# A change to a kernel

A Trainium2 kernel in Tile for eight cores. Each change is traced through the code before it is run; then its result is given, and at the end why.

## The inputs

From the reference program:

~~~python
D_MODEL = 1024
BATCH = 1
SEQ = 1024
DEPTH = 1
CHUNK = 64
MEM_LEN = 256
CONV_DIM = D_MODEL
CONV_WIDTH = 3
SB_HEADS = 16
SB_HEAD_DIM = 64
SB_DIM = SB_HEADS * SB_HEAD_DIM
SB_BLOCK = 128
X_HEADS = 4
X_HEAD_DIM = 256
X_DIM = X_HEADS * X_HEAD_DIM
N_BRANCH = 3
D_FF = 4 * D_MODEL
EPS = 1e-6
IN_SPLITS = [CONV_DIM, CONV_DIM, CONV_DIM, SB_DIM, SB_DIM, SB_DIM, X_DIM, N_BRANCH * D_MODEL]
IN_COLS = int(sum(IN_SPLITS))
kernel_name = "hybrid_conv_stickbreaking_memxattn_block"
_drawn_inputs = setup_float32
def setup_float32(seed: int = 0) -> dict:
    key = jax.random.key(0)
    ks = jax.random.split(key, 20)
    f32 = jnp.float32
    def nrm(k, shape, fan_in):
        return jax.random.normal(k, shape, f32) * (fan_in ** -0.5)
    def gain(k, shape):
        return 1.0 + 0.02 * jax.random.normal(k, shape, f32)
    L = DEPTH
    return {
        "x": jax.random.normal(ks[0], (BATCH, SEQ, D_MODEL), f32),
        "mem": jax.random.normal(ks[1], (BATCH, MEM_LEN, D_MODEL), f32),
        "g_mix": gain(ks[2], (L, D_MODEL)),
        "g_mem": gain(ks[3], (L, D_MODEL)),
        "w_in": nrm(ks[4], (L, D_MODEL, IN_COLS), D_MODEL),
        "conv_w": nrm(ks[5], (L, CONV_WIDTH, CONV_DIM), CONV_WIDTH),
        "w_conv_out": nrm(ks[6], (L, CONV_DIM, D_MODEL), CONV_DIM),
        "w_sb_out": nrm(ks[7], (L, SB_DIM, D_MODEL), SB_DIM),
        "q_norm_g": gain(ks[8], (L, X_HEAD_DIM)),
        "k_norm_g": gain(ks[9], (L, X_HEAD_DIM)),
        "w_mem_kv": nrm(ks[10], (L, D_MODEL, 2 * X_DIM), D_MODEL),
        "w_x_out": nrm(ks[11], (L, X_DIM, D_MODEL), X_DIM),
        "w_out": nrm(ks[12], (L, D_MODEL, D_MODEL), D_MODEL),
        "g_mlp": gain(ks[13], (L, D_MODEL)),
        "w_up": nrm(ks[14], (L, D_MODEL, D_FF), D_MODEL),
        "w_down": nrm(ks[15], (L, D_FF, D_MODEL), D_FF),
    }
def setup_float32(seed=0):
    import zlib
    import numpy as np
    out = dict(_drawn_inputs(seed))
    spreads = {}
    factors = {'g_mix': 2.896, 'g_mem': 8.0, 'q_norm_g': 8.0, 'k_norm_g': 8.0, 'g_mlp': 12.154}
    for name, (base, spread) in spreads.items():
        noise = np.random.default_rng([zlib.crc32(name.encode()), seed]).standard_normal(out[name].shape)
        drawn = base * np.exp(spread * noise) if base else spread * noise
        out[name] = __import__('jax').numpy.asarray(drawn.astype(out[name].dtype))
    for name, factor in factors.items():
        out[name] = (out[name] * factor).astype(out[name].dtype)
    return out
def setup_inputs():
    return {k: jnp.asarray(v).astype(jnp.bfloat16) for k, v in setup_float32(0).items()}
~~~

## The kernel

This version passes the check below.

~~~python
import concourse.bass as bass
import concourse.tile as tile
from concourse import mybir
from concourse.masks import make_identity
from concourse.kernels.custom_comms.mesh import (
    tile_mesh_allgather_device,
    tile_mesh_alltoall_device,
)
BF = mybir.dt.bfloat16
F16 = mybir.dt.float16
F32 = mybir.dt.float32
ACT = mybir.ActivationFunctionType
ALU = mybir.AluOpType
AX = mybir.AxisListType
GROUPS = [list(range(8))]
EPS = 1e-6
ZMAX = 44.0
def input_shard_spec():
    eight = ("core_a", "core_b", "hbm")
    return {
        "w_mem_kv": (None, None, eight),
        "conv_w": (None, None, eight),
    }
def kernel(tc, ins, outs):
    nc = tc.nc
    x = ins["x"][0]
    mem = ins["mem"][0]
    w_in = ins["w_in"][0]
    out = outs[0][0]
    sp_id = nc.sync.partition_id()
    dv_id = nc.vector.partition_id()
    with (
        tc.tile_pool(name="const", bufs=1) as const,
        tc.tile_pool(name="keep", bufs=1) as keep,
        tc.tile_pool(name="wbig", bufs=5) as wbig,
        tc.tile_pool(name="psum", bufs=1, space=bass.MemoryType.PSUM) as psum,
    ):
        def ps(name, shape=(128, 512), dt=F32, tag="ps", bufs=2):
            return psum.tile(list(shape), dt, tag=tag, name=name, bufs=bufs)
        def wload(pool, src, name):
            t = pool.tile([128, 8, 1024], BF, tag="w", name=name)
            nc.sync.dma_start(out=t[:], in_=src.rearrange("(k p) n -> p k n", p=128))
            return t
        ident = const.tile([128, 128], BF, name="ident")
        make_identity(nc, ident[:])
        tri = const.tile([128, 128], F16, name="tri")
        ones = const.tile([128, 128], F16, name="ones")
        mneg = const.tile([128, 128], BF, name="mneg")
        onesb = const.tile([128, 1], BF, name="onesb")
        nc.gpsimd.memset(ones[:], -1.0)
        nc.gpsimd.memset(onesb[:], 1.0)
        epsc = const.tile([128, 1], F32, name="epsc")
        nc.gpsimd.memset(epsc[:], EPS)
        nc.gpsimd.affine_select(
            out=tri[:], in_=ones[:], compare_op=ALU.is_ge, fill=0.0, base=0,
            pattern=[[-1, 128]], channel_multiplier=1,
        )
        nc.gpsimd.memset(mneg[:], 0.0)
        nc.gpsimd.affine_select(
            out=mneg[:], in_=mneg[:], compare_op=ALU.is_gt, fill=-30000.0, base=0,
            pattern=[[1, 128]], channel_multiplier=-1,
        )
        vec = const.tile([32, 128], BF, name="vec")
        for i, nm in enumerate(["g_mix", "g_mem", "g_mlp"]):
            nc.scalar.dma_start(out=vec[8 * i : 8 * i + 8, :], in_=ins[nm].rearrange("o (k p) -> (o k) p", p=128))
        nc.scalar.dma_start(out=vec[24:26, :], in_=ins["q_norm_g"].rearrange("o (k p) -> (o k) p", p=128))
        nc.scalar.dma_start(out=vec[26:28, :], in_=ins["k_norm_g"].rearrange("o (k p) -> (o k) p", p=128))
        nc.scalar.dma_start(out=vec[28:31, :], in_=ins["conv_w"][0])
        vcol = const.tile([128, 31], F32, name="vcol")
        gqk = const.tile([128, 2], F32, name="gqk")
        pv = ps("pv", (128, 32), BF, tag="t", bufs=1)
        nc.tensor.transpose(pv[:, 0:31], vec[0:31, :], ident[0:31, 0:31])
        nc.vector.tensor_copy(out=vcol[:], in_=pv[:, 0:31])
        nc.vector.scalar_tensor_tensor(
            out=gqk[:], in0=vcol[:, 24:26], scalar=1.0 / 16.0, in1=vcol[:, 26:28], op0=ALU.mult, op1=ALU.mult
        )
        def rstd_of(pool, ss, n, width, name):
            r = pool.tile([128, width], F32, tag="rstd", name=name, bufs=4)
            nc.scalar.activation(out=r[:], in_=ss, func=ACT.Ln, scale=1.0 / n, bias=epsc[:])
            nc.scalar.activation(out=r[:], in_=r[:], func=ACT.Exp, scale=-0.5)
            return r
        hoT = keep.tile([128, 8, 128], BF, name="hoT")
        xown = keep.tile([128, 1024], BF, name="xown")
        xoT = keep.tile([128, 8, 128], BF, name="xoT")
        kvall = keep.tile([128, 8, 512], BF, name="kvall")
        recv = {n: keep.tile([128, 8, 128], BF, name="recv_" + n) for n in ("u", "s", "g0", "g1", "g2")}
        with tc.tile_pool(name="pha", bufs=1) as pa:
            hT = pa.tile([128, 8, 1024], BF, name="hT")
            wg = {}
            def load_win(name, group, n=1):
                t = pa.tile([128, 8, 128], BF, tag="win", name="w_" + name, bufs=6)
                nc.sync.dma_start(
                    out=t[:],
                    in_=w_in[:, bass.ds(sp_id * 128 + group * 1024, 128)].rearrange("(k p) n -> p k n", p=128),
                )
                wg[name] = t
            xt = []
            def load_x(i):
                t = pa.tile([128, 1024], BF, tag="xt", name=f"xt{i}", bufs=4)
                nc.sync.dma_start(out=t[:], in_=x[i * 128 : i * 128 + 128, :])
                xt.append(t)
            for i in range(4):
                load_x(i)
            load_win("q", 3)
            load_win("k", 4)
            load_win("v", 5)
            for i in range(4, 8):
                load_x(i)
            memt = []
            for i in range(2):
                t = pa.tile([128, 1024], BF, tag="xt", name=f"memt{i}", bufs=4)
                nc.sync.dma_start(out=t[:], in_=mem[i * 128 : i * 128 + 128, :])
                memt.append(t)
            wkv = pa.tile([128, 8, 256], BF, name="wkv")
            nc.sync.dma_start(out=wkv[:], in_=ins["w_mem_kv"][0].rearrange("(k p) n -> p k n", p=128))
            load_win("ch", 0)
            load_win("cc", 2)
            load_win("cb", 1)
            nc.sync.dma_start(out=xown[:], in_=x[bass.ds(sp_id * 128, 128), :])
            for i in range(3):
                load_win(f"g{i}", 7 + i)
            wxq = wload(wbig, w_in[:, 6144:7168], "wxq")
            wxo = wload(wbig, ins["w_x_out"][0], "wxo")
            wco = wload(wbig, ins["w_conv_out"][0], "wco")
            wso = wload(wbig, ins["w_sb_out"][0], "wso")
            wou = wload(wbig, ins["w_out"][0], "wou")
            def norm_T(src, dst, gofs):
                junk = pa.tile([128, 1024], BF, tag="junk", name="junk", bufs=1)
                ss = pa.tile([128, 1], F32, tag="ss", name="ss", bufs=4)
                nc.scalar.activation(out=junk[:], in_=src[:], func=ACT.Square, accum_out=ss[:])
                r = rstd_of(pa, ss[:], 1024, 1, "rstd")
                hn = pa.tile([128, 1024], BF, tag="hn", name="hn", bufs=2)
                nc.vector.tensor_scalar(out=hn[:], in0=src[:], scalar1=r[:], scalar2=None, op0=ALU.mult)
                pt = ps("pt", (128, 8, 128), BF, tag="t", bufs=1)
                for k in range(8):
                    nc.tensor.transpose(pt[:, k, :], hn[:, k * 128 : k * 128 + 128], ident[:])
                nc.vector.tensor_tensor(
                    out=dst, in0=pt[:],
                    in1=vcol[:, gofs : gofs + 8].unsqueeze(2).to_broadcast([128, 8, 128]), op=ALU.mult,
                )
            for i in range(8):
                norm_T(xt[i], hT[:, :, i * 128 : i * 128 + 128], 0)
            qT = pa.tile([128, 1024], BF, name="qT")
            kp = [pa.tile([128, 1024], BF, name=f"kp{h}") for h in range(2)]
            vp = pa.tile([128, 8, 2, 128], BF, name="vp")
            nc.gpsimd.memset(kp[0][64:128, :], 0.0)
            nc.gpsimd.memset(kp[1][0:64, :], 0.0)
            nc.gpsimd.memset(vp[:, :, 0, 64:128], 0.0)
            nc.gpsimd.memset(vp[:, :, 1, 0:64], 0.0)
            def proj(name, j):
                p = ps("p_" + name)
                for k in range(8):
                    nc.tensor.matmul(
                        p[:], wg[name][:, k, :], hT[:, k, j * 512 : j * 512 + 512], start=(k == 0), stop=(k == 7)
                    )
                return p
            def qkv(j):
                c = slice(j * 512, j * 512 + 512)
                p = proj("q", j)
                nc.vector.tensor_scalar(out=qT[:, c], in0=p[:], scalar1=0.125, scalar2=None, op0=ALU.mult)
                p = proj("k", j)
                nc.vector.tensor_copy(out=kp[0][0:64, c], in_=p[0:64, :])
                nc.vector.tensor_copy(out=kp[1][64:128, c], in_=p[64:128, :])
                p = ps("p_v", (128, 4, 128))
                for i in range(4):
                    tt = 4 * j + i
                    for k in range(8):
                        nc.tensor.matmul(
                            p[:, i, :], hT[:, k, tt * 128 : tt * 128 + 128], wg["v"][:, k, :],
                            start=(k == 0), stop=(k == 7),
                        )
                nc.vector.tensor_copy(out=vp[:, 4 * j : 4 * j + 4, 0, 0:64], in_=p[:, :, 0:64])
                nc.vector.tensor_copy(out=vp[:, 4 * j : 4 * j + 4, 1, 64:128], in_=p[:, :, 64:128])
            oT = pa.tile([128, 8, 128], BF, name="oT")
            def sb(j):
                po = ps("po", tag="o", bufs=1)
                nb = 4 * j + 4
                first = True
                spsum = [None, None]
                for b in reversed(range(nb)):
                    c0 = max(0, 128 * b - 512 * j)
                    n = 512 - c0
                    diag = 128 * b >= 512 * j
                    for h in range(2):
                        z = ps("z", tag="z", bufs=4)
                        zz = z[:, c0:512]
                        nc.tensor.matmul(
                            zz, kp[h][:, b * 128 : b * 128 + 128], qT[:, j * 512 + c0 : j * 512 + 512],
                            start=True, stop=False, skip_group_check=True,
                        )
                        if diag:
                            nc.tensor.matmul(
                                z[:, c0 : c0 + 128], ident[:], mneg[:], start=False, stop=False, skip_group_check=True
                            )
                        nc.vector.tensor_scalar(out=zz, in0=zz, scalar1=ZMAX, scalar2=None, op0=ALU.min)
                        e = pa.tile([128, 512], F32, tag="e", name="e", bufs=3)
                        nc.scalar.activation(out=e[:, c0:512], in_=zz, func=ACT.Exp)
                        s = pa.tile([128, 512], F16, tag="s", name="s", bufs=4)
                        nc.scalar.activation(out=s[:, c0:512], in_=e[:, c0:512], func=ACT.Ln, bias=1.0)
                        nc.tensor.matmul(zz, tri[:], s[:, c0:512], start=False, stop=spsum[h] is None, skip_group_check=True)
                        if spsum[h] is not None:
                            old, o0 = spsum[h]
                            nc.tensor.matmul(
                                z[:, o0:512], ones[:], old[:, o0:512], start=False, stop=True, skip_group_check=True
                            )
                        if b > 0:
                            if spsum[h] is None:
                                spsum[h] = (s, c0)
                            else:
                                old, o0 = spsum[h]
                                new = pa.tile([128, 512], F16, tag=f"sps{h}", name="sps", bufs=2)
                                nc.gpsimd.tensor_tensor(
                                    out=new[:, o0:512], in0=old[:, o0:512], in1=s[:, o0:512], op=ALU.add
                                )
                                if c0 < o0:
                                    nc.gpsimd.tensor_copy(out=new[:, c0:o0], in_=s[:, c0:o0])
                                spsum[h] = (new, c0)
                        a = pa.tile([128, 512], BF, tag="a", name="a", bufs=4)
                        nc.scalar.activation(out=a[:, c0:512], in_=zz, func=ACT.Exp)
                        nc.tensor.matmul(
                            po[:, c0:512], vp[:, b, h, :], a[:, c0:512],
                            start=first, stop=(b == 0 and h == 1), skip_group_check=True,
                        )
                        first = False
                nc.vector.tensor_copy(out=oT[:, 4 * j : 4 * j + 4, :], in_=po[:].rearrange("p (b t) -> p b t", b=4))
            nc.scalar.preload_act_table_set("natural_log_exp_and_others")
            qkv(0)
            sb(0)
            qkv(1)
            sb(1)
            tile_mesh_alltoall_device(tc, recv["s"][:], oT[:], replica_groups=GROUPS, stream="s")
            memT = pa.tile([128, 8, 256], BF, name="memT")
            for i in range(2):
                norm_T(memt[i], memT[:, :, i * 128 : i * 128 + 128], 8)
            pk = ps("pk", (128, 2, 256))
            for i in range(2):
                for k in range(8):
                    nc.tensor.matmul(
                        pk[:, i, :], memT[:, k, i * 128 : i * 128 + 128], wkv[:, k, :], start=(k == 0), stop=(k == 7)
                    )
            buf = pa.tile([128, 2, 512], BF, name="buf")
            nc.vector.tensor_copy(out=buf[:, 1, :], in_=pk[:].rearrange("p a b -> p (a b)"))
            kss = pa.tile([128, 2], F32, name="kss")
            kj = pa.tile([128, 256], BF, name="kj")
            for i in range(2):
                nc.scalar.activation(out=kj[:], in_=pk[:, i, :], func=ACT.Square, accum_out=kss[:, i : i + 1])
            rk = rstd_of(pa, kss[:], 256, 2, "rk")
            kn = pa.tile([128, 2, 256], BF, name="kn")
            for i in range(2):
                nc.vector.tensor_scalar(
                    out=kn[:, i, :], in0=pk[:, i, :], scalar1=rk[:, i : i + 1], scalar2=None, op0=ALU.mult
                )
            pkt = ps("pkt", (128, 2, 256), BF, tag="t", bufs=1)
            for i in range(2):
                for d in range(2):
                    nc.tensor.transpose(pkt[:, d, i * 128 : i * 128 + 128], kn[:, i, d * 128 : d * 128 + 128], ident[:])
            for d in range(2):
                nc.vector.tensor_scalar(
                    out=buf[:, 0, d * 256 : d * 256 + 256], in0=pkt[:, d, :], scalar1=gqk[:, d : d + 1],
                    scalar2=None, op0=ALU.mult,
                )
            pay = pa.tile([128, 512], BF, name="pay")
            nc.vector.tensor_copy(out=pay[:], in_=buf[:].rearrange("p a b -> p (a b)")[:, bass.ds((dv_id // 4) * 512, 512)])
            tile_mesh_allgather_device(tc, kvall[:], pay[:], "R P F -> S P R F", replica_groups=GROUPS, stream="kv")
            nc.vector.tensor_copy(out=hoT[:], in_=hT[:, :, bass.ds(dv_id * 128, 128)])
            cp = pa.tile([128, 1026], F32, name="cp")
            nc.gpsimd.memset(cp[:, 0:2], 0.0)
            uT = pa.tile([128, 8, 128], BF, name="uT")
            for j in range(2):
                p = proj("ch", j)
                ch = pa.tile([128, 512], F32, tag="cv", name="ch", bufs=3)
                nc.scalar.activation(out=ch[:], in_=p[:], func=ACT.Copy)
                p = proj("cc", j)
                nc.vector.tensor_tensor(out=cp[:, 2 + 512 * j : 514 + 512 * j], in0=p[:], in1=ch[:], op=ALU.mult)
                p = proj("cb", j)
                acc = pa.tile([128, 512], F32, tag="cv", name="acc", bufs=3)
                lo = 512 * j
                nc.gpsimd.tensor_scalar(
                    out=acc[:], in0=cp[:, lo + 2 : lo + 514], scalar1=vcol[:, 30:31], scalar2=None, op0=ALU.mult
                )
                for w in (1, 0):
                    nc.vector.scalar_tensor_tensor(
                        out=acc[:], in0=cp[:, lo + w : lo + w + 512], scalar=vcol[:, 28 + w : 29 + w], in1=acc[:],
                        op0=ALU.mult, op1=ALU.add,
                    )
                nc.vector.tensor_tensor(
                    out=uT[:, 4 * j : 4 * j + 4, :].rearrange("p a b -> p (a b)"), in0=p[:], in1=acc[:], op=ALU.mult
                )
            tile_mesh_alltoall_device(tc, recv["u"][:], uT[:], replica_groups=GROUPS, stream="u")
            for i in range(3):
                gT = pa.tile([128, 8, 128], BF, tag="gT", name=f"gT{i}", bufs=2)
                for j in range(2):
                    p = proj(f"g{i}", j)
                    nc.scalar.activation(
                        out=gT[:, 4 * j : 4 * j + 4, :].rearrange("p a b -> p (a b)"), in_=p[:], func=ACT.Sigmoid
                    )
                tile_mesh_alltoall_device(tc, recv[f"g{i}"][:], gT[:], replica_groups=GROUPS, stream=f"g{i}")
        with (
            tc.tile_pool(name="phb", bufs=1, reuse_waits="tile") as pb,
            tc.tile_pool(name="wbig2", bufs=3, reuse_waits="tile") as wbig2,
        ):
            up_src = ins["w_up"][0]
            dn_src = ins["w_down"][0]
            wup = [wload(wbig2 if i < 3 else wbig, up_src[:, i * 1024 : i * 1024 + 1024], f"wup{i}") for i in range(4)]
            wdn = [wload(wbig, dn_src[i * 1024 : i * 1024 + 1024, :], f"wdn{i}") for i in range(4)]
            pt = ps("pxo", (128, 8, 128), BF, tag="t", bufs=1)
            for k in range(8):
                nc.tensor.transpose(pt[:, k, :], xown[:, k * 128 : k * 128 + 128], ident[:])
            nc.vector.tensor_copy(out=xoT[:], in_=pt[:])
            def mm_T(w, rhs, half, name, tag="z", bufs=4):
                p = ps(name, (128, 4, 128), tag=tag, bufs=bufs)
                for c in range(4):
                    col = (4 * half + c) * 128
                    for k in range(8):
                        nc.tensor.matmul(
                            p[:, c, :], w[:, k, col : col + 128], rhs[:, k, :], start=(k == 0), stop=(k == 7)
                        )
                return p
            qx = pb.tile([128, 8, 128], BF, name="qx")
            qsq = pb.tile([128, 8, 128], BF, name="qsq")
            for half in range(2):
                p = mm_T(wxq, hoT, half, "pxq", tag="ps", bufs=2)
                nc.vector.tensor_copy(out=qx[:, 4 * half : 4 * half + 4, :], in_=p[:])
                nc.scalar.activation(out=qsq[:, 4 * half : 4 * half + 4, :], in_=p[:], func=ACT.Square)
            pss = ps("pss", (128, 4), tag="t", bufs=1)
            for h in range(4):
                for d in range(2):
                    nc.tensor.matmul(
                        pss[:, h : h + 1], qsq[:, 2 * h + d, :], onesb[:], start=(d == 0), stop=(d == 1)
                    )
            rq = rstd_of(pb, pss[:], 256, 4, "rq")
            mx = pb.tile([128, 4], F32, name="mx")
            den = pb.tile([128, 4], F32, name="den")
            pr = pb.tile([128, 4, 256], BF, name="pr")
            for hh in range(2):
                p = ps("psc", (128, 2, 256), tag="z", bufs=4)
                for i in range(2):
                    h = 2 * hh + i
                    for d in range(2):
                        nc.tensor.matmul(
                            p[:, i, :], qx[:, 2 * h + d, :], kvall[:, h, d * 256 : d * 256 + 256],
                            start=(d == 0), stop=(d == 1),
                        )
                nc.vector.tensor_reduce(out=mx[:, 2 * hh : 2 * hh + 2], in_=p[:], axis=AX.X, op=ALU.max)
                nm = pb.tile([128, 2], F32, tag="nm", name="nm", bufs=2)
                nc.vector.scalar_tensor_tensor(
                    out=nm[:], in0=mx[:, 2 * hh : 2 * hh + 2], scalar=-1.0, in1=rq[:, 2 * hh : 2 * hh + 2],
                    op0=ALU.mult, op1=ALU.mult,
                )
                for i in range(2):
                    h = 2 * hh + i
                    nc.scalar.activation(
                        out=pr[:, h, :], in_=p[:, i, :], func=ACT.Exp, bias=nm[:, i : i + 1], scale=rq[:, h : h + 1],
                        accum_out=den[:, h : h + 1],
                    )
            rden = pb.tile([128, 4], F32, name="rden")
            nc.vector.reciprocal(out=rden[:], in_=den[:])
            for h in range(4):
                nc.vector.tensor_scalar(
                    out=pr[:, h, :], in0=pr[:, h, :], scalar1=rden[:, h : h + 1], scalar2=None, op0=ALU.mult
                )
            ppt = ps("ppt", (128, 8, 128), BF, tag="t", bufs=1)
            for h in range(4):
                for m in range(2):
                    nc.tensor.transpose(ppt[:, 2 * h + m, :], pr[:, h, m * 128 : m * 128 + 128], ident[:])
            prT = pb.tile([128, 8, 128], BF, name="prT")
            nc.vector.tensor_copy(out=prT[:], in_=ppt[:])
            ox = pb.tile([128, 8, 128], BF, name="ox")
            for half in range(2):
                p = ps("pox", (128, 4, 128), tag="z", bufs=4)
                for c in range(4):
                    h, d = 2 * half + c // 2, c % 2
                    for m in range(2):
                        nc.tensor.matmul(
                            p[:, c, :], kvall[:, 4 + h, m * 256 + d * 128 : m * 256 + d * 128 + 128],
                            prT[:, 2 * h + m, :], start=(m == 0), stop=(m == 1),
                        )
                nc.vector.tensor_copy(out=ox[:, 4 * half : 4 * half + 4, :], in_=p[:])
            mg = pb.tile([128, 8, 128], F32, name="mg")
            mgb = pb.tile([128, 8, 128], BF, name="mgb")
            for i, (w, rhs, g) in enumerate(((wxo, ox, "g2"), (wco, recv["u"], "g0"), (wso, recv["s"], "g1"))):
                for half in range(2):
                    hs = slice(4 * half, 4 * half + 4)
                    p = mm_T(w, rhs, half, "py")
                    if i == 0:
                        nc.vector.tensor_tensor(out=mg[:, hs, :], in0=p[:], in1=recv[g][:, hs, :], op=ALU.mult)
                    else:
                        t = pb.tile([128, 4, 128], F32, tag="mt", name="mt", bufs=2)
                        nc.vector.tensor_tensor(out=t[:], in0=p[:], in1=recv[g][:, hs, :], op=ALU.mult)
                        nc.vector.tensor_tensor(
                            out=(mg if i == 1 else mgb)[:, hs, :], in0=t[:], in1=mg[:, hs, :], op=ALU.add
                        )
            x2 = pb.tile([128, 8, 128], BF, name="x2")
            h2 = pb.tile([128, 8, 128], BF, name="h2")
            xsq = pb.tile([128, 8, 128], BF, name="xsq")
            for half in range(2):
                hs = slice(4 * half, 4 * half + 4)
                p = mm_T(wou, mgb, half, "px2")
                x2f = pb.tile([128, 4, 128], F32, tag="x2f", name="x2f", bufs=2)
                nc.vector.tensor_tensor(out=x2f[:], in0=p[:], in1=xoT[:, hs, :], op=ALU.add)
                nc.vector.tensor_tensor(
                    out=h2[:, hs, :], in0=x2f[:],
                    in1=vcol[:, 16 + 4 * half : 20 + 4 * half].unsqueeze(2).to_broadcast([128, 4, 128]), op=ALU.mult,
                )
                nc.gpsimd.tensor_copy(out=x2[:, hs, :], in_=x2f[:])
                nc.scalar.activation(out=xsq[:, hs, :], in_=x2f[:], func=ACT.Square)
            aT = pb.tile([128, 32, 128], BF, name="aT")
            for i in range(8):
                p = mm_T(wup[i // 2], h2, i % 2, "pup")
                r = pb.tile([128, 4, 128], F32, tag="relu", name="relu", bufs=2)
                nc.scalar.activation(out=r[:], in_=p[:], func=ACT.Relu)
                nc.vector.tensor_tensor(out=aT[:, 4 * i : 4 * i + 4, :], in0=r[:], in1=p[:], op=ALU.mult)
            pms = ps("pms", (128, 1), tag="t", bufs=1)
            for k in range(8):
                nc.tensor.matmul(pms[:], xsq[:, k, :], onesb[:], start=(k == 0), stop=(k == 7))
            r2 = pb.tile([128, 1], F32, name="r2")
            nc.vector.tensor_scalar(
                out=r2[:], in0=pms[:], scalar1=1.0 / 1024, scalar2=EPS, op0=ALU.mult, op1=ALU.add
            )
            nc.vector.reciprocal(out=r2[:], in_=r2[:])
            x2t = pb.tile([128, 1024], BF, name="x2t")
            px = ps("px2t", (128, 8, 128), BF, tag="t", bufs=1)
            for k in range(8):
                nc.tensor.transpose(px[:, k, :], x2[:, k, :], ident[:])
            nc.vector.tensor_copy(out=x2t[:], in_=px[:].rearrange("p a b -> p (a b)"))
            for c in range(4):
                cs = slice(256 * c, 256 * c + 256)
                p = ps("pdn", (128, 256), tag="ps", bufs=2)
                for k in range(32):
                    nc.tensor.matmul(
                        p[:], aT[:, k, :], wdn[k // 8][:, k % 8, cs], start=(k == 0), stop=(k == 31)
                    )
                mine = pb.tile([128, 256], BF, tag="mine", name="mine", bufs=2)
                nc.vector.scalar_tensor_tensor(
                    out=mine[:], in0=p[:], scalar=r2[:], in1=x2t[:, cs], op0=ALU.mult, op1=ALU.add
                )
                every = pb.tile([128, 8, 256], BF, tag="every", name="every", bufs=2)
                tile_mesh_allgather_device(
                    tc, every[:], mine[:], "R P F -> S P R F", replica_groups=GROUPS, stream=f"out{c % 2}"
                )
                nc.scalar.dma_start(out=out.rearrange("(r p) f -> p r f", p=128)[:, :, cs], in_=every[:])
~~~

## The check

Each version is built for the chip and then run in the instruction-level simulator with its race detector on. The run must end, and the outputs must be finite and agree with the reference within bounds. A version can fail by a data race, a semaphore race, a deadlock, NaN or inf, wrong values, a read of memory that it has not written, or a refusal by the build. The simulator fills memory that was never written with NaN and refuses most reads of bytes that still belong to an earlier tile. Tile gives a tile its slot at its first write; tiles of one tag take their slots in the order in which the code first writes them, while other ready work may be reordered; a deadlock over slots is found when the kernel is built.

## Change 1, to the kernel above

~~~diff
--- before.py
+++ after.py
@@ -32,20 +32,22 @@
     with (
         tc.tile_pool(name="const", bufs=1) as const,
         tc.tile_pool(name="keep", bufs=1) as keep,
-        tc.tile_pool(name="wbig", bufs=5) as wbig,
-        tc.tile_pool(name="psum", bufs=1, space=bass.MemoryType.PSUM) as psum,
+        tc.tile_pool(name="wbig", bufs=6) as wbig,
     ):
+        psum_cm = tc.tile_pool(name="psum", bufs=1, space=bass.MemoryType.PSUM)
+        psum = psum_cm.__enter__()
         def ps(name, shape=(128, 512), dt=F32, tag="ps", bufs=2):
             return psum.tile(list(shape), dt, tag=tag, name=name, bufs=bufs)
         def wload(pool, src, name):
             t = pool.tile([128, 8, 1024], BF, tag="w", name=name)
             nc.sync.dma_start(out=t[:], in_=src.rearrange("(k p) n -> p k n", p=128))
             return t
+        nc.scalar.preload_act_table_set("natural_log_exp_and_others")
         ident = const.tile([128, 128], BF, name="ident")
         make_identity(nc, ident[:])
         tri = const.tile([128, 128], F16, name="tri")
         ones = const.tile([128, 128], F16, name="ones")
-        mneg = const.tile([128, 128], BF, name="mneg")
+        msk = const.tile([128, 128], F32, name="msk")
         onesb = const.tile([128, 1], BF, name="onesb")
         nc.gpsimd.memset(ones[:], -1.0)
         nc.gpsimd.memset(onesb[:], 1.0)
@@ -55,17 +57,17 @@
             out=tri[:], in_=ones[:], compare_op=ALU.is_ge, fill=0.0, base=0,
             pattern=[[-1, 128]], channel_multiplier=1,
         )
-        nc.gpsimd.memset(mneg[:], 0.0)
+        nc.gpsimd.memset(msk[:], ZMAX)
         nc.gpsimd.affine_select(
-            out=mneg[:], in_=mneg[:], compare_op=ALU.is_gt, fill=-30000.0, base=0,
+            out=msk[:], in_=msk[:], compare_op=ALU.is_gt, fill=-30000.0, base=0,
             pattern=[[1, 128]], channel_multiplier=-1,
         )
         vec = const.tile([32, 128], BF, name="vec")
         for i, nm in enumerate(["g_mix", "g_mem", "g_mlp"]):
-            nc.scalar.dma_start(out=vec[8 * i : 8 * i + 8, :], in_=ins[nm].rearrange("o (k p) -> (o k) p", p=128))
-        nc.scalar.dma_start(out=vec[24:26, :], in_=ins["q_norm_g"].rearrange("o (k p) -> (o k) p", p=128))
-        nc.scalar.dma_start(out=vec[26:28, :], in_=ins["k_norm_g"].rearrange("o (k p) -> (o k) p", p=128))
-        nc.scalar.dma_start(out=vec[28:31, :], in_=ins["conv_w"][0])
+            nc.gpsimd.dma_start(out=vec[8 * i : 8 * i + 8, :], in_=ins[nm].rearrange("o (k p) -> (o k) p", p=128))
+        nc.gpsimd.dma_start(out=vec[24:26, :], in_=ins["q_norm_g"].rearrange("o (k p) -> (o k) p", p=128))
+        nc.gpsimd.dma_start(out=vec[26:28, :], in_=ins["k_norm_g"].rearrange("o (k p) -> (o k) p", p=128))
+        nc.gpsimd.dma_start(out=vec[28:31, :], in_=ins["conv_w"][0])
         vcol = const.tile([128, 31], F32, name="vcol")
         gqk = const.tile([128, 2], F32, name="gqk")
         pv = ps("pv", (128, 32), BF, tag="t", bufs=1)
@@ -79,57 +81,56 @@
             nc.scalar.activation(out=r[:], in_=ss, func=ACT.Ln, scale=1.0 / n, bias=epsc[:])
             nc.scalar.activation(out=r[:], in_=r[:], func=ACT.Exp, scale=-0.5)
             return r
-        hoT = keep.tile([128, 8, 128], BF, name="hoT")
-        xown = keep.tile([128, 1024], BF, name="xown")
-        xoT = keep.tile([128, 8, 128], BF, name="xoT")
         kvall = keep.tile([128, 8, 512], BF, name="kvall")
-        recv = {n: keep.tile([128, 8, 128], BF, name="recv_" + n) for n in ("u", "s", "g0", "g1", "g2")}
+        recv = {n: keep.tile([128, 8, 128], BF, name="recv_" + n) for n in ("u", "s", "q", "g0", "g1", "g2")}
         with tc.tile_pool(name="pha", bufs=1) as pa:
             hT = pa.tile([128, 8, 1024], BF, name="hT")
+            qT = pa.tile([128, 1024], BF, name="qT")
+            kp = [pa.tile([128, 1024], BF, name=f"kp{h}") for h in range(2)]
+            vp = pa.tile([128, 8, 2, 128], BF, name="vp")
+            nc.gpsimd.memset(kp[0][64:128, :], 0.0)
+            nc.gpsimd.memset(kp[1][0:64, :], 0.0)
+            nc.gpsimd.memset(vp[:, :, 0, 64:128], 0.0)
+            nc.gpsimd.memset(vp[:, :, 1, 0:64], 0.0)
             wg = {}
-            def load_win(name, group, n=1):
-                t = pa.tile([128, 8, 128], BF, tag="win", name="w_" + name, bufs=6)
+            def load_win(name, group):
+                t = pa.tile([128, 8, 128], BF, tag="win", name="w_" + name, bufs=10)
                 nc.sync.dma_start(
                     out=t[:],
                     in_=w_in[:, bass.ds(sp_id * 128 + group * 1024, 128)].rearrange("(k p) n -> p k n", p=128),
                 )
                 wg[name] = t
+            p0_cm = tc.tile_pool(name="p0", bufs=1)
+            p0 = p0_cm.__enter__()
             xt = []
-            def load_x(i):
-                t = pa.tile([128, 1024], BF, tag="xt", name=f"xt{i}", bufs=4)
+            for i in range(8):
+                t = p0.tile([128, 1024], BF, tag="xt", name=f"xt{i}", bufs=8)
                 nc.sync.dma_start(out=t[:], in_=x[i * 128 : i * 128 + 128, :])
                 xt.append(t)
-            for i in range(4):
-                load_x(i)
-            load_win("q", 3)
-            load_win("k", 4)
-            load_win("v", 5)
-            for i in range(4, 8):
-                load_x(i)
             memt = []
             for i in range(2):
-                t = pa.tile([128, 1024], BF, tag="xt", name=f"memt{i}", bufs=4)
+                t = p0.tile([128, 1024], BF, tag="xt", name=f"memt{i}", bufs=8)
                 nc.sync.dma_start(out=t[:], in_=mem[i * 128 : i * 128 + 128, :])
                 memt.append(t)
-            wkv = pa.tile([128, 8, 256], BF, name="wkv")
+            wkv = p0.tile([128, 8, 256], BF, name="wkv")
             nc.sync.dma_start(out=wkv[:], in_=ins["w_mem_kv"][0].rearrange("(k p) n -> p k n", p=128))
-            load_win("ch", 0)
-            load_win("cc", 2)
-            load_win("cb", 1)
-            nc.sync.dma_start(out=xown[:], in_=x[bass.ds(sp_id * 128, 128), :])
-            for i in range(3):
+            for nm, g in (("q", 3), ("k", 4), ("v", 5), ("xq", 6), ("ch", 0), ("cc", 2), ("cb", 1)):
+                load_win(nm, g)
+            for i in (2, 0, 1):
                 load_win(f"g{i}", 7 + i)
-            wxq = wload(wbig, w_in[:, 6144:7168], "wxq")
             wxo = wload(wbig, ins["w_x_out"][0], "wxo")
             wco = wload(wbig, ins["w_conv_out"][0], "wco")
             wso = wload(wbig, ins["w_sb_out"][0], "wso")
             wou = wload(wbig, ins["w_out"][0], "wou")
+            up_src = ins["w_up"][0]
+            dn_src = ins["w_down"][0]
+            wup = [wload(wbig, up_src[:, i * 1024 : i * 1024 + 1024], f"wup{i}") for i in range(2)]
             def norm_T(src, dst, gofs):
-                junk = pa.tile([128, 1024], BF, tag="junk", name="junk", bufs=1)
-                ss = pa.tile([128, 1], F32, tag="ss", name="ss", bufs=4)
+                junk = p0.tile([128, 1024], BF, tag="junk", name="junk", bufs=1)
+                ss = p0.tile([128, 1], F32, tag="ss", name="ss", bufs=4)
                 nc.scalar.activation(out=junk[:], in_=src[:], func=ACT.Square, accum_out=ss[:])
-                r = rstd_of(pa, ss[:], 1024, 1, "rstd")
-                hn = pa.tile([128, 1024], BF, tag="hn", name="hn", bufs=2)
+                r = rstd_of(p0, ss[:], 1024, 1, "rstd")
+                hn = p0.tile([128, 1024], BF, tag="hn", name="hn", bufs=3)
                 nc.vector.tensor_scalar(out=hn[:], in0=src[:], scalar1=r[:], scalar2=None, op0=ALU.mult)
                 pt = ps("pt", (128, 8, 128), BF, tag="t", bufs=1)
                 for k in range(8):
@@ -140,13 +141,42 @@
                 )
             for i in range(8):
                 norm_T(xt[i], hT[:, :, i * 128 : i * 128 + 128], 0)
-            qT = pa.tile([128, 1024], BF, name="qT")
-            kp = [pa.tile([128, 1024], BF, name=f"kp{h}") for h in range(2)]
-            vp = pa.tile([128, 8, 2, 128], BF, name="vp")
-            nc.gpsimd.memset(kp[0][64:128, :], 0.0)
-            nc.gpsimd.memset(kp[1][0:64, :], 0.0)
-            nc.gpsimd.memset(vp[:, :, 0, 64:128], 0.0)
-            nc.gpsimd.memset(vp[:, :, 1, 0:64], 0.0)
+            memT = p0.tile([128, 8, 256], BF, name="memT")
+            for i in range(2):
+                norm_T(memt[i], memT[:, :, i * 128 : i * 128 + 128], 8)
+            pk = ps("pk", (128, 2, 256))
+            for i in range(2):
+                for k in range(8):
+                    nc.tensor.matmul(
+                        pk[:, i, :], memT[:, k, i * 128 : i * 128 + 128], wkv[:, k, :], start=(k == 0), stop=(k == 7)
+                    )
+            buf = p0.tile([128, 2, 512], BF, name="buf")
+            nc.vector.tensor_copy(out=buf[:, 1, :], in_=pk[:].rearrange("p a b -> p (a b)"))
+            kss = p0.tile([128, 2], F32, name="kss")
+            kj = p0.tile([128, 256], BF, name="kj")
+            for i in range(2):
+                nc.scalar.activation(out=kj[:], in_=pk[:, i, :], func=ACT.Square, accum_out=kss[:, i : i + 1])
+            rk = rstd_of(p0, kss[:], 256, 2, "rk")
+            kn = p0.tile([128, 2, 256], BF, name="kn")
+            for i in range(2):
+                nc.vector.tensor_scalar(
+                    out=kn[:, i, :], in0=pk[:, i, :], scalar1=rk[:, i : i + 1], scalar2=None, op0=ALU.mult
+                )
+            pkt = ps("pkt", (128, 2, 256), BF, tag="t", bufs=1)
+            for i in range(2):
+                for d in range(2):
+                    nc.tensor.transpose(pkt[:, d, i * 128 : i * 128 + 128], kn[:, i, d * 128 : d * 128 + 128], ident[:])
+            for d in range(2):
+                nc.vector.tensor_scalar(
+                    out=buf[:, 0, d * 256 : d * 256 + 256], in0=pkt[:, d, :], scalar1=gqk[:, d : d + 1],
+                    scalar2=None, op0=ALU.mult,
+                )
+            pay = p0.tile([128, 512], BF, name="pay")
+            nc.vector.tensor_copy(out=pay[:], in_=buf[:].rearrange("p a b -> p (a b)")[:, bass.ds((dv_id // 4) * 512, 512)])
+            tile_mesh_allgather_device(tc, kvall[:], pay[:], "R P F -> S P R F", replica_groups=GROUPS, stream="kv")
+            p0_cm.__exit__(None, None, None)
+            p1_cm = tc.tile_pool(name="p1", bufs=1, reuse_waits="tile")
+            p1 = p1_cm.__enter__()
             def proj(name, j):
                 p = ps("p_" + name)
                 for k in range(8):
@@ -171,109 +201,83 @@
                         )
                 nc.vector.tensor_copy(out=vp[:, 4 * j : 4 * j + 4, 0, 0:64], in_=p[:, :, 0:64])
                 nc.vector.tensor_copy(out=vp[:, 4 * j : 4 * j + 4, 1, 64:128], in_=p[:, :, 64:128])
-            oT = pa.tile([128, 8, 128], BF, name="oT")
+            oT = p1.tile([128, 8, 128], BF, name="oT")
             def sb(j):
                 po = ps("po", tag="o", bufs=1)
                 nb = 4 * j + 4
+                prev = None
                 first = True
-                spsum = [None, None]
                 for b in reversed(range(nb)):
                     c0 = max(0, 128 * b - 512 * j)
-                    n = 512 - c0
                     diag = 128 * b >= 512 * j
+                    z = ps("z", (128, 2, 512), tag="z", bufs=2)
+                    zz = z[:, :, c0:512]
                     for h in range(2):
-                        z = ps("z", tag="z", bufs=4)
-                        zz = z[:, c0:512]
-                        nc.tensor.matmul(
-                            zz, kp[h][:, b * 128 : b * 128 + 128], qT[:, j * 512 + c0 : j * 512 + 512],
+                        nc.tensor.matmul(
+                            z[:, h, c0:512], kp[h][:, b * 128 : b * 128 + 128], qT[:, j * 512 + c0 : j * 512 + 512],
                             start=True, stop=False, skip_group_check=True,
                         )
-                        if diag:
+                    cc = c0
+                    if diag:
+                        zd = z[:, :, c0 : c0 + 128]
+                        nc.vector.tensor_tensor(
+                            out=zd, in0=zd, in1=msk[:].unsqueeze(1).to_broadcast([128, 2, 128]), op=ALU.min
+                        )
+                        cc = c0 + 128
+                    if cc < 512:
+                        zr = z[:, :, cc:512]
+                        nc.vector.tensor_scalar(out=zr, in0=zr, scalar1=ZMAX, scalar2=None, op0=ALU.min)
+                    e = p1.tile([128, 2, 512], F32, tag="e", name="e", bufs=2)
+                    nc.scalar.activation(out=e[:, :, c0:512], in_=zz, func=ACT.Exp)
+                    s = p1.tile([128, 2, 512], F16, tag="s", name="s", bufs=3)
+                    nc.scalar.activation(out=s[:, :, c0:512], in_=e[:, :, c0:512], func=ACT.Ln, bias=1.0)
+                    for h in range(2):
+                        nc.tensor.matmul(
+                            z[:, h, c0:512], tri[:], s[:, h, c0:512], start=False, stop=prev is None, skip_group_check=True
+                        )
+                    if prev is not None:
+                        old, o0 = prev
+                        for h in range(2):
                             nc.tensor.matmul(
-                                z[:, c0 : c0 + 128], ident[:], mneg[:], start=False, stop=False, skip_group_check=True
+                                z[:, h, o0:512], ones[:], old[:, h, o0:512], start=False, stop=True, skip_group_check=True
                             )
-                        nc.vector.tensor_scalar(out=zz, in0=zz, scalar1=ZMAX, scalar2=None, op0=ALU.min)
-                        e = pa.tile([128, 512], F32, tag="e", name="e", bufs=3)
-                        nc.scalar.activation(out=e[:, c0:512], in_=zz, func=ACT.Exp)
-                        s = pa.tile([128, 512], F16, tag="s", name="s", bufs=4)
-                        nc.scalar.activation(out=s[:, c0:512], in_=e[:, c0:512], func=ACT.Ln, bias=1.0)
-                        nc.tensor.matmul(zz, tri[:], s[:, c0:512], start=False, stop=spsum[h] is None, skip_group_check=True)
-                        if spsum[h] is not None:
-                            old, o0 = spsum[h]
-                            nc.tensor.matmul(
-                                z[:, o0:512], ones[:], old[:, o0:512], start=False, stop=True, skip_group_check=True
+                    if b > 0:
+                        if prev is None:
+                            prev = (s, c0)
+                        else:
+                            old, o0 = prev
+                            new = p1.tile([128, 2, 512], F16, tag="sps", name="sps", bufs=2)
+                            nc.gpsimd.tensor_tensor(
+                                out=new[:, :, o0:512], in0=old[:, :, o0:512], in1=s[:, :, o0:512], op=ALU.add
                             )
-                        if b > 0:
-                            if spsum[h] is None:
-                                spsum[h] = (s, c0)
-                            else:
-                                old, o0 = spsum[h]
-                                new = pa.tile([128, 512], F16, tag=f"sps{h}", name="sps", bufs=2)
-                                nc.gpsimd.tensor_tensor(
-                                    out=new[:, o0:512], in0=old[:, o0:512], in1=s[:, o0:512], op=ALU.add
-                                )
-                                if c0 < o0:
-                                    nc.gpsimd.tensor_copy(out=new[:, c0:o0], in_=s[:, c0:o0])
-                                spsum[h] = (new, c0)
-                        a = pa.tile([128, 512], BF, tag="a", name="a", bufs=4)
-                        nc.scalar.activation(out=a[:, c0:512], in_=zz, func=ACT.Exp)
-                        nc.tensor.matmul(
-                            po[:, c0:512], vp[:, b, h, :], a[:, c0:512],
+                            if c0 < o0:
+                                nc.gpsimd.tensor_copy(out=new[:, :, c0:o0], in_=s[:, :, c0:o0])
+                            prev = (new, c0)
+                    a = p1.tile([128, 2, 512], BF, tag="a", name="a", bufs=2)
+                    nc.scalar.activation(out=a[:, :, c0:512], in_=zz, func=ACT.Exp)
+                    for h in range(2):
+                        nc.tensor.matmul(
+                            po[:, c0:512], vp[:, b, h, :], a[:, h, c0:512],
                             start=first, stop=(b == 0 and h == 1), skip_group_check=True,
                         )
                         first = False
                 nc.vector.tensor_copy(out=oT[:, 4 * j : 4 * j + 4, :], in_=po[:].rearrange("p (b t) -> p b t", b=4))
-            nc.scalar.preload_act_table_set("natural_log_exp_and_others")
             qkv(0)
             sb(0)
             qkv(1)
             sb(1)
             tile_mesh_alltoall_device(tc, recv["s"][:], oT[:], replica_groups=GROUPS, stream="s")
-            memT = pa.tile([128, 8, 256], BF, name="memT")
-            for i in range(2):
-                norm_T(memt[i], memT[:, :, i * 128 : i * 128 + 128], 8)
-            pk = ps("pk", (128, 2, 256))
-            for i in range(2):
-                for k in range(8):
-                    nc.tensor.matmul(
-                        pk[:, i, :], memT[:, k, i * 128 : i * 128 + 128], wkv[:, k, :], start=(k == 0), stop=(k == 7)
-                    )
-            buf = pa.tile([128, 2, 512], BF, name="buf")
-            nc.vector.tensor_copy(out=buf[:, 1, :], in_=pk[:].rearrange("p a b -> p (a b)"))
-            kss = pa.tile([128, 2], F32, name="kss")
-            kj = pa.tile([128, 256], BF, name="kj")
-            for i in range(2):
-                nc.scalar.activation(out=kj[:], in_=pk[:, i, :], func=ACT.Square, accum_out=kss[:, i : i + 1])
-            rk = rstd_of(pa, kss[:], 256, 2, "rk")
-            kn = pa.tile([128, 2, 256], BF, name="kn")
-            for i in range(2):
-                nc.vector.tensor_scalar(
-                    out=kn[:, i, :], in0=pk[:, i, :], scalar1=rk[:, i : i + 1], scalar2=None, op0=ALU.mult
-                )
-            pkt = ps("pkt", (128, 2, 256), BF, tag="t", bufs=1)
-            for i in range(2):
-                for d in range(2):
-                    nc.tensor.transpose(pkt[:, d, i * 128 : i * 128 + 128], kn[:, i, d * 128 : d * 128 + 128], ident[:])
-            for d in range(2):
-                nc.vector.tensor_scalar(
-                    out=buf[:, 0, d * 256 : d * 256 + 256], in0=pkt[:, d, :], scalar1=gqk[:, d : d + 1],
-                    scalar2=None, op0=ALU.mult,
-                )
-            pay = pa.tile([128, 512], BF, name="pay")
-            nc.vector.tensor_copy(out=pay[:], in_=buf[:].rearrange("p a b -> p (a b)")[:, bass.ds((dv_id // 4) * 512, 512)])
-            tile_mesh_allgather_device(tc, kvall[:], pay[:], "R P F -> S P R F", replica_groups=GROUPS, stream="kv")
-            nc.vector.tensor_copy(out=hoT[:], in_=hT[:, :, bass.ds(dv_id * 128, 128)])
-            cp = pa.tile([128, 1026], F32, name="cp")
+            cp = p1.tile([128, 1026], F32, name="cp")
             nc.gpsimd.memset(cp[:, 0:2], 0.0)
-            uT = pa.tile([128, 8, 128], BF, name="uT")
+            uT = p1.tile([128, 8, 128], BF, name="uT")
             for j in range(2):
                 p = proj("ch", j)
-                ch = pa.tile([128, 512], F32, tag="cv", name="ch", bufs=3)
+                ch = p1.tile([128, 512], F32, tag="cv", name="ch", bufs=3)
                 nc.scalar.activation(out=ch[:], in_=p[:], func=ACT.Copy)
                 p = proj("cc", j)
                 nc.vector.tensor_tensor(out=cp[:, 2 + 512 * j : 514 + 512 * j], in0=p[:], in1=ch[:], op=ALU.mult)
                 p = proj("cb", j)
-                acc = pa.tile([128, 512], F32, tag="cv", name="acc", bufs=3)
+                acc = p1.tile([128, 512], F32, tag="cv", name="acc", bufs=3)
                 lo = 512 * j
                 nc.gpsimd.tensor_scalar(
                     out=acc[:], in0=cp[:, lo + 2 : lo + 514], scalar1=vcol[:, 30:31], scalar2=None, op0=ALU.mult
@@ -287,27 +291,38 @@
                     out=uT[:, 4 * j : 4 * j + 4, :].rearrange("p a b -> p (a b)"), in0=p[:], in1=acc[:], op=ALU.mult
                 )
             tile_mesh_alltoall_device(tc, recv["u"][:], uT[:], replica_groups=GROUPS, stream="u")
-            for i in range(3):
-                gT = pa.tile([128, 8, 128], BF, tag="gT", name=f"gT{i}", bufs=2)
+            qxT = p1.tile([128, 8, 128], BF, name="qxT")
+            for j in range(2):
+                p = proj("xq", j)
+                nc.vector.tensor_copy(out=qxT[:, 4 * j : 4 * j + 4, :].rearrange("p a b -> p (a b)"), in_=p[:])
+            tile_mesh_alltoall_device(tc, recv["q"][:], qxT[:], replica_groups=GROUPS, stream="q")
+            for i in (2, 0, 1):
+                gT = p1.tile([128, 8, 128], BF, tag="gT", name=f"gT{i}", bufs=2)
                 for j in range(2):
                     p = proj(f"g{i}", j)
                     nc.scalar.activation(
                         out=gT[:, 4 * j : 4 * j + 4, :].rearrange("p a b -> p (a b)"), in_=p[:], func=ACT.Sigmoid
                     )
                 tile_mesh_alltoall_device(tc, recv[f"g{i}"][:], gT[:], replica_groups=GROUPS, stream=f"g{i}")
+            p1_cm.__exit__(None, None, None)
+        psum_cm.__exit__(None, None, None)
+        psum_cm = tc.tile_pool(name="psumb", bufs=1, space=bass.MemoryType.PSUM, reuse_waits="tile")
+        psum = psum_cm.__enter__()
         with (
             tc.tile_pool(name="phb", bufs=1, reuse_waits="tile") as pb,
             tc.tile_pool(name="wbig2", bufs=3, reuse_waits="tile") as wbig2,
         ):
-            up_src = ins["w_up"][0]
-            dn_src = ins["w_down"][0]
-            wup = [wload(wbig2 if i < 3 else wbig, up_src[:, i * 1024 : i * 1024 + 1024], f"wup{i}") for i in range(4)]
-            wdn = [wload(wbig, dn_src[i * 1024 : i * 1024 + 1024, :], f"wdn{i}") for i in range(4)]
+            xown = pb.tile([128, 1024], BF, name="xown")
+            xoT = pb.tile([128, 8, 128], BF, name="xoT")
+            nc.sync.dma_start(out=xown[:], in_=x[bass.ds(sp_id * 128, 128), :])
+            for i in (2, 3):
+                wup.append(wload(wbig2, up_src[:, i * 1024 : i * 1024 + 1024], f"wup{i}"))
+            wdn = [wload(wbig2 if i < 1 else wbig, dn_src[i * 1024 : i * 1024 + 1024, :], f"wdn{i}") for i in range(4)]
             pt = ps("pxo", (128, 8, 128), BF, tag="t", bufs=1)
             for k in range(8):
                 nc.tensor.transpose(pt[:, k, :], xown[:, k * 128 : k * 128 + 128], ident[:])
             nc.vector.tensor_copy(out=xoT[:], in_=pt[:])
-            def mm_T(w, rhs, half, name, tag="z", bufs=4):
+            def mm_T(w, rhs, half, name, tag="z2", bufs=5):
                 p = ps(name, (128, 4, 128), tag=tag, bufs=bufs)
                 for c in range(4):
                     col = (4 * half + c) * 128
@@ -316,12 +331,9 @@
                             p[:, c, :], w[:, k, col : col + 128], rhs[:, k, :], start=(k == 0), stop=(k == 7)
                         )
                 return p
-            qx = pb.tile([128, 8, 128], BF, name="qx")
+            qx = recv["q"]
             qsq = pb.tile([128, 8, 128], BF, name="qsq")
-            for half in range(2):
-                p = mm_T(wxq, hoT, half, "pxq", tag="ps", bufs=2)
-                nc.vector.tensor_copy(out=qx[:, 4 * half : 4 * half + 4, :], in_=p[:])
-                nc.scalar.activation(out=qsq[:, 4 * half : 4 * half + 4, :], in_=p[:], func=ACT.Square)
+            nc.vector.tensor_tensor(out=qsq[:], in0=qx[:], in1=qx[:], op=ALU.mult)
             pss = ps("pss", (128, 4), tag="t", bufs=1)
             for h in range(4):
                 for d in range(2):
@@ -333,7 +345,7 @@
             den = pb.tile([128, 4], F32, name="den")
             pr = pb.tile([128, 4, 256], BF, name="pr")
             for hh in range(2):
-                p = ps("psc", (128, 2, 256), tag="z", bufs=4)
+                p = ps("psc", (128, 2, 256), tag="z2", bufs=5)
                 for i in range(2):
                     h = 2 * hh + i
                     for d in range(2):
@@ -367,7 +379,7 @@
             nc.vector.tensor_copy(out=prT[:], in_=ppt[:])
             ox = pb.tile([128, 8, 128], BF, name="ox")
             for half in range(2):
-                p = ps("pox", (128, 4, 128), tag="z", bufs=4)
+                p = ps("pox", (128, 4, 128), tag="z2", bufs=5)
                 for c in range(4):
                     h, d = 2 * half + c // 2, c % 2
                     for m in range(2):
@@ -439,3 +451,4 @@
                     tc, every[:], mine[:], "R P F -> S P R F", replica_groups=GROUPS, stream=f"out{c % 2}"
                 )
                 nc.scalar.dma_start(out=out.rearrange("(r p) f -> p r f", p=128)[:, :, cs], in_=every[:])
+        psum_cm.__exit__(None, None, None)
~~~

### Trace

1. The hunks, in order.
- Pools: `wbig` goes from 5 to 6 slots of 16 KiB. The PSUM pool is opened by hand.
- The table preload moves to the top. `mneg` (BF) becomes `msk` (F32, ZMAX / -30000). The `vec` loads move from `nc.scalar` to `nc.gpsimd`.
- `keep` loses `hoT`, `xown` and `xoT`, and gains `recv["q"]`.
- `pha`: the memsets of `kp`/`vp` move up, and `win` gets 10 slots. `p0` holds x, mem, the norms and the memory K/V work, which moves before the attention. `wxq` is dropped, and `wup[0..1]` goes into `wbig`.
- `p1` (`reuse_waits="tile"`) holds attention, conv, `qxT` and gates. `z` is `(128, 2, 512)` with two slots.
- The `psumb` pool has tag `z2` with 5 slots.
- `phb` gains `xown` and `xoT`, and loses `qx`. `wbig2` still has 3 slots. `qsq` comes from `recv["q"]`.

2. PSUM space. Phase A: `t` is 1 bank (8*128*2 = 2 KiB), `ps` 2, `o` 1, and `z` is 2 slots of 2*512*4 = 4096 bytes, which is 4 banks. The sum is 8 of 8. Phase B: `t` 1, `ps` 2, `z2` 5, again 8. `ps()` looks up `psum` when called, so after `psum = psum_cm.__enter__()` it uses the second pool, and no call to it lies between the exit and that line.

3. Does the mask still mask? `affine_select` keeps `in_` where f - p > 0, so allowed entries hold 44 and the others -30000. `op=ALU.min` gives min(z, 44) or -30000. Exp gives 0, Ln with bias 1 gives 0, and the second Exp gives 0, as before. The instruction has one PSUM tensor input (`zd`) and one SBUF F32 input, which is within the one-PSUM-input limit of the Trainium skill's PSUM page, and the output is 4-byte.

4. Attention loop by hand.
- j=0, b=3: c0=384, diag, cc=512, so the plain clamp is skipped. `prev` is None, so the tri matmul stops the group, and `prev=(s,384)`.
- b=2: c0=256, msk on 256:384, clamp on 384:512. The `ones` matmul covers 384:512. `new` takes the sum in 384:512 and a copy in 256:384, so all of 256:512 is written.
- j=1, b=3: c0=0, diag false, clamp on 0:512, o0=0.
- b=0: no new `sps`, and `stop` is set at h=1.

Each head's `start=True` clears the bits of its own bank only, since h steps 2 KiB. The accumulating matmuls stay inside columns c0:512 whose bits that first matmul set. The engine writes between them leave the bits set, so the tri product adds onto the clamped value. On `po`, the very first matmul covers 384:512 with start; later columns find their bits clear and overwrite. Head 1 of b=3 adds.

5. Slot cycles in `p1`. `s` has 3 slots: the first s lives until `new` of the next b is formed, and later ones end in their own trip. `sps` has 2 slots, and `new` needs only `old` beside it. `a` and `e` have 2 and die in their trip. `z` has 2 and dies at the second Exp. No trip needs a later first write.

6. Weights on the sync queue. `xt` has 8 slots: memt0 and memt1 wait for the norms of x0 and x1, whose loads are ahead of them. `win` has 10 slots for 10 loads. `wbig` takes wxo, wco, wso, wou, wup0, wup1, all fresh. In phase B the queue carries xown, wup2, wup3 and wdn0 (`wbig2`), then wdn1..3, reusing the slots of wxo, wco and wso. Those are read by `py`, which depends on gates and collectives of phase A whose operands were loaded earlier. The collectives' bodies are not printed. No cycle shows.

7. The q path. Group 6 reads columns 6144 + 128*core, the old `wxq` range. `qxT` is [feature, token block, token], the layout of `uT`, and the same all-to-all fills `recv["q"]` as [feature, block, own token]. That is what `qx[:, 2 * h + d, :]` reads. `recv["q"]` is written before `qsq` reads it. `kvall` is written in `p0` by the moved gather; `gqk`, `wkv` and `memT` are written before use.

8. SBUF, phase A, in bytes per partition, small tiles rounded to 32. `const`: 256*3 + 512 + 32 + 32 + 256 + 128 + 32 = 1760. `keep`: 8192 + 6*2048 = 20480. `wbig`: 6*16384 = 98304. `pha`: 16384 + 2048 + 4096 + 4096 + 20480 = 47104. `p1`: 2048 + 8192 + 6144 + 4096 + 4096 + 4128 + 2048 + 6144 + 2048 + 4096 = 43040. The sum is 210688. The Trainium skill's SBUF page gives 224 KiB less 16 KiB of descriptor scratch, about 208 KiB = 212992, so about 2 KiB remain. `p0` is smaller than `p1`. The old phase A adds to about 211232, so this phase is not larger than what already fitted.

9. SBUF, phase B. Does the extra `wbig` slot still fit once `phb` and `wbig2` are open? `const`, `keep` and `wbig` stay open: 1760 + 20480 + 98304 = 120544. `wbig2` at `bufs=3` adds 49152, giving 169696.

`phb`, one tag after another:
- xown, xoT, qsq: 6144.
- rstd 128, mx 32, den 32, pr 2048, nm 64, rden 32: 2336, running 8480.
- prT, ox: 4096, running 12576.
- mg 4096, mgb 2048, mt 2*2048: 10240, running 22816.
- x2, h2, xsq: 6144, running 28960.
- x2f 4096, aT 8192, relu 4096: 16384, running 45344.
- r2 32, x2t 2048, mine 1024, every 2*4096: 11296, running 56640.

The total is 169696 + 56640 = 226336, which is 13344 over 212992.

10. The same sum on the passing code, to test the limit: const 1504, keep 24576, wbig 81920, wbig2 49152, phb 54592 (qx and qsq instead of xown, xoT and qsq). That is 211744, just under 212992. The change adds 16384 for the sixth slot, 256 for the mask and 2048 in `phb`, and takes 4096 from `keep`: +14592, which gives 226336 again. Closing `pha` does not help, for it is already outside this sum. The total would fit only if the whole 224 KiB (229376) could be given out, and the new `nc.gpsimd.dma_start` lines use the software descriptor path that the reserved 16 KiB serves.

11. Remaining places. The moved `vec` loads are plain DMAs to distinct partitions, and the transpose waits on them as on any tile. `kp`/`vp` zeros are written before the projections. `p0`, `p1` and the PSUM pools exit in nesting order.

12. Weighing. The arithmetic, masking, banks and slot order all close. The space sum of phase B does not: the nine 16 KiB weight slots plus `phb`, `keep` and `const` pass the usable partition size by about 13 KiB, on every schedule and before any instruction runs. The forecast is that the build refuses the kernel for lack of SBUF. The remaining doubt is whether the builder's exact limit lies above 208 KiB.

Verdict before the run: the build refuses it (chance of passing: 32 in 100).

### Result

The version was refused by the build.

~~~text
ValueError: Not enough space for pool "wbig2" with 48 kb per partition, max_allocated=0 in MemoryType.SB. There was 34.8125 kb per partition left
Pool allocated at kernel.py:345
~~~

## Trying a fix

Step 9 found this fault: the message's 48 kb is `wbig2` with `bufs=3`, and 34.8125 kb is what the other open pools leave. The repair must supply 13.1875 kb; a two-slot `wbig2` keeps all six `wbig` slots, with `wdn0` moved to `wbig`.

~~~diff
--- before.py
+++ after.py
@@ -311,5 +311,5 @@
         with (
             tc.tile_pool(name="phb", bufs=1, reuse_waits="tile") as pb,
-            tc.tile_pool(name="wbig2", bufs=3, reuse_waits="tile") as wbig2,
+            tc.tile_pool(name="wbig2", bufs=2, reuse_waits="tile") as wbig2,
         ):
             xown = pb.tile([128, 1024], BF, name="xown")
@@ -318,5 +318,5 @@
             for i in (2, 3):
                 wup.append(wload(wbig2, up_src[:, i * 1024 : i * 1024 + 1024], f"wup{i}"))
-            wdn = [wload(wbig2 if i < 1 else wbig, dn_src[i * 1024 : i * 1024 + 1024, :], f"wdn{i}") for i in range(4)]
+            wdn = [wload(wbig, dn_src[i * 1024 : i * 1024 + 1024, :], f"wdn{i}") for i in range(4)]
             pt = ps("pxo", (128, 8, 128), BF, tag="t", bufs=1)
             for k in range(8):
~~~

Two slots ask for 32 kb of the 34.8125 kb left, so 2.8125 kb remain. `wup2` and `wup3` fill them. The four `wdn` loads take the slots of `wxo`, `wco`, `wso` and `wou`; the last waits for `px2`, which needs no `wdn`, as in the passing kernel. What remains is a fault that the refusal hid, in the reordered phases or the extra all-to-all `q`, whose body is not printed. Chance of passing: 86 in 100.

The patched version passed the check.

The pass confirms that two `wbig2` slots fit and that no fault the refusal hid shows in the check; the patched version was not run on a chip. The patch cures the fault. It gives up the third `wbig2` slot, so `wdn0` waits for a slot of `wbig` to be released instead of taking a fresh one. The six `wbig` slots and the rest of the change stay. The two hunks were tested only together.

## Why change 1 failed

The rule comes from the message: pools open together must fit in one partition. The Trainium skill's SBUF page puts the usable size at about 208 KiB.

What protected these lines before the change was the count of eight weight slots, 5 in `wbig` and 3 in `wbig2`. The change made it nine, and `pha` had already closed, so nothing was left to give back. The patched version returns to eight, now 6 and 2.

On a chip. The build refuses this version, so no program exists and nothing reaches a chip.

The trace in hindsight. The forecast was right, and by the right cause. Step 9 decided it, and step 10's sum on the passing code confirmed it.

Step 9, "13344 over 212992": the message implies 13504. Its sum recounts to 226336, so 160 bytes are unexplained, in tiles not printed or in the limit.

Step 10, "would fit only if the whole 224 KiB (229376) could be given out": any limit of 226336 or more would do.

The result answers step 12's open doubt as far as the trace's sums hold: with them the builder's limit comes to 212832, which is not above 208 KiB. Step 6 rested in part on the unprinted collective bodies. The patched version passed with them, but with `wdn0` in `wbig`, so the run bears on that part only for this order of slots.

To carry over. When a change adds a slot or a tile to a pool, or keeps a pool open longer, sum in bytes every pool open in each phase that the pool spans, against the passing version's sum there and the usable partition size.
